# A change to a kernel

A Trainium2 kernel in raw Bass. Each change is traced through the code before it is run; then its result is given, and at the end why.

## The inputs

From the reference program:

~~~python
D_MODEL = 1024
BATCH = 1
SEQ = 256
DEPTH = 2
N_HEADS = 8
QK_NOPE_DIM = 128
QK_ROPE_DIM = 64
QK_DIM = QK_NOPE_DIM + QK_ROPE_DIM
V_HEAD_DIM = 128
Q_LORA_RANK = 384
KV_LORA_RANK = 256
ROPE_THETA = 10000.0
Q_BLOCK = 128
POOL_WINDOWS = (2, 4, 8, 16)
N_POOL_GROUPS = 4
POOL_GROUP_DIM = 128
POOL_DIM = N_POOL_GROUPS * POOL_GROUP_DIM
N_BRANCHES = 2
IN_DIM = POOL_DIM + Q_LORA_RANK + KV_LORA_RANK + QK_ROPE_DIM + N_BRANCHES * D_MODEL
SPLIT_POINTS = (POOL_DIM,
                POOL_DIM + Q_LORA_RANK,
                POOL_DIM + Q_LORA_RANK + KV_LORA_RANK,
                POOL_DIM + Q_LORA_RANK + KV_LORA_RANK + QK_ROPE_DIM)
D_FF = 2816
NORM_EPS = 1e-6
kernel_name = "macaron_gated_pool_mla_trunk"
_drawn_inputs = setup_inputs
def setup_inputs(seed: int = 0) -> dict:
    key = jax.random.key(seed)
    ks = jax.random.split(key, 24)
    f32 = jnp.float32
    def w(k, shape, fan_in):
        return jax.random.normal(k, shape, f32) * (fan_in ** -0.5)
    def gain(k, shape):
        return 1.0 + 0.02 * jax.random.normal(k, shape, f32)
    L, D = DEPTH, D_MODEL
    offsets = jax.random.randint(ks[1], (BATCH, 1), 0, 4096, dtype=jnp.int32)
    positions = offsets + jnp.arange(SEQ, dtype=jnp.int32)[None, :]
    return {
        "x": jax.random.normal(ks[0], (BATCH, SEQ, D), f32),
        "positions": positions,
        "norm_ffn1": gain(ks[2], (L, D)),
        "ffn1_up": w(ks[3], (L, D, 2 * D_FF), D),
        "ffn1_down": w(ks[4], (L, D_FF, D), D_FF),
        "norm_mix": gain(ks[5], (L, D)),
        "w_in": w(ks[6], (L, D, IN_DIM), D),
        "b_gate": 0.02 * jax.random.normal(ks[7], (L, N_BRANCHES * D), f32),
        "pool_maps": w(ks[8], (L, N_POOL_GROUPS, POOL_GROUP_DIM, POOL_GROUP_DIM), POOL_GROUP_DIM),
        "pool_scale": 1.0 + 0.1 * jax.random.normal(ks[9], (L, POOL_DIM), f32),
        "w_pool_proj": w(ks[10], (L, POOL_DIM, D), POOL_DIM),
        "q_latent_norm": gain(ks[11], (L, Q_LORA_RANK)),
        "w_uq": w(ks[12], (L, Q_LORA_RANK, N_HEADS * QK_DIM), Q_LORA_RANK),
        "kv_latent_norm": gain(ks[13], (L, KV_LORA_RANK)),
        "w_ukv": w(ks[14], (L, KV_LORA_RANK, N_HEADS * (QK_NOPE_DIM + V_HEAD_DIM)), KV_LORA_RANK),
        "w_attn_proj": w(ks[15], (L, N_HEADS * V_HEAD_DIM, D), N_HEADS * V_HEAD_DIM),
        "w_out": w(ks[16], (L, D, D), D),
        "norm_ffn2": gain(ks[17], (L, D)),
        "ffn2_up": w(ks[18], (L, D, 2 * D_FF), D),
        "ffn2_down": w(ks[19], (L, D_FF, D), D_FF),
        "final_norm": gain(ks[20], (D,)),
    }
def setup_inputs(seed=0):
    import zlib
    import numpy as np
    out = dict(_drawn_inputs(seed))
    spreads = {}
    factors = {'norm_ffn1': 4.667,
     'norm_mix': 4.07,
     'b_gate': 8.0,
     'q_latent_norm': 8.0,
     'kv_latent_norm': 8.0,
     'norm_ffn2': 5.67,
     'final_norm': 2.956}
    for name, (base, spread) in spreads.items():
        noise = np.random.default_rng([zlib.crc32(name.encode()), seed]).standard_normal(out[name].shape)
        drawn = base * np.exp(spread * noise) if base else spread * noise
        out[name] = __import__('jax').numpy.asarray(drawn.astype(out[name].dtype))
    for name, factor in factors.items():
        out[name] = (out[name] * factor).astype(out[name].dtype)
    return out
~~~

## The kernel

This version passes the check below. Parts that the changes do not touch are left out, as marked.

~~~python
import numpy as np
from contextlib import ExitStack
import concourse.bass as bass
from concourse import mybir
F32 = mybir.dt.float32
F32R = mybir.dt.float32r
I32 = mybir.dt.int32
ACT = mybir.ActivationFunctionType
ALU = mybir.AluOpType
AX = mybir.AxisListType
P = 128
S, D, DEPTH = 256, 1024, 2
TB = S // P
KD = D // P
HEADS, NOPE, ROPE, VD = 8, 128, 64, 128
QK = NOPE + ROPE
QR, KVR = 384, 256
WINDOWS = (2, 4, 8, 16)
PG = len(WINDOWS)
RAMP = max(WINDOWS)
POOL = PG * P
FF = 2816
EPS = 1e-6
THETA = 10000.0
SCALE = float(QK) ** -0.5
MASKED = -1e30
CH = 256
NCH = FF // CH
KCH = CH // P
GROUP = 2048
RING = 3
N512 = 512
PAIRS = HEADS // 2
C_POOL, C_Q, C_KV, C_GATE = 0, POOL, POOL + QR, POOL + QR + KVR + ROPE
KVW = KVR + ROPE
FFN_GROUPS = 3 * NCH
M_Q, M_KV, M_POOL, M_G0, M_G1, M_G2, M_MAPS, M_G3 = 0, 2, 4, 6, 8, 10, 12, 13
M_PAIR = 15
M_PP = M_PAIR + 2 * PAIRS
M_AP = M_PP + 2
M_WO = M_AP + 4
MIX_GROUPS = M_WO + 4
MIX0 = FFN_GROUPS
FFN2_0 = FFN_GROUPS + MIX_GROUPS
GROUPS = 2 * FFN_GROUPS + MIX_GROUPS
UPS = (NCH, 1, NCH - 1)
assert GROUPS % RING == 0 and FFN2_0 % RING == 0 and FFN_GROUPS % RING == 0
ROUND = 1.5 * 2.0 ** 23
TWO_PI = (6.28125, float(np.float32(0.0019350051879882812)), 3.0199159819344e-07)
PI_LOW = float(np.nextafter(np.float32(np.pi), np.float32(0)))
ROT_STEPS = 5 + TB + 2 * 8 + 6
QN, QRO, KN, VV = range(4)
PART_ORDER = [(p, part) for p in range(2) for part in (QN, QRO, KN, VV)]
PART_ORDER += [(2, QN), (2, QRO), (2, KN), (3, QN), (3, QRO), (2, VV), (3, KN), (3, VV)]
GU_BANK, TR_BANK = 4, 6
NORM_T_BANK = ((6, 7), (0, 2))
MERGE_T_BANK = ((6, 7), (3, 1))
def shape_constants():
    ident = np.eye(P, dtype=np.float32)
    causal = np.where(np.arange(P)[:, None] >= np.arange(P)[None, :], 0.0, MASKED).astype(np.float32)
    t = np.arange(S)
    window = np.zeros((S, PG, S), np.float32)
    inv_count = np.zeros((PG, S), np.float32)
    for g, w in enumerate(WINDOWS):
        inside = (t[:, None] <= t[None, :]) & (t[:, None] > t[None, :] - w)
        count = np.minimum(t + 1, w)
        window[:, g] = inside - np.eye(S) * count[None, :]
        inv_count[g] = np.float32(1.0) / count.astype(np.float32)
    window = np.concatenate([window[:P].reshape(P, -1), window[P:, :, P:].reshape(P, -1)], axis=1)
    half = ROPE // 2
    freq = np.float32(THETA) ** (-np.arange(0, ROPE, 2, dtype=np.float32) / np.float32(ROPE))
    freq = freq.astype(np.float32)
    quarter = np.float32(np.pi / 2)
    freq_f = np.tile(freq, 4)[:, None] * np.ones((1, S), np.float32)
    phase_f = np.repeat([quarter, quarter, 0, 0], half)[:, None] * np.ones((1, S), np.float32)
    sign_f = np.repeat([1, 1, -1, 1], half)[:, None] * np.ones((1, S), np.float32)
    freq_t = np.tile(freq, 4 * TB)[None] * np.ones((P, 1), np.float32)
    phase_t = np.tile(np.repeat([quarter, quarter, 0, 0], half), TB)[None] * np.ones((P, 1), np.float32)
    sign_t = np.tile(np.repeat([1, 1, -1, 1], half), TB)[None] * np.ones((P, 1), np.float32)
    rotary = np.stack([np.concatenate([a, b], axis=1) for a, b in
                       ((freq_f, freq_t), (phase_f, phase_t), (sign_f, sign_t))], axis=1)
    return {
        "c_ident": ident, "c_causal": causal, "c_window": window.astype(np.float32),
        "c_inv_count": np.ascontiguousarray(inv_count[None, :, :RAMP]), "c_rotary": rotary.astype(np.float32),
    }
class Event:
    def __init__(self, sem, per_layer, first=0):
        self.sem, self.per_layer, self.first = sem, per_layer, first
    def upto(self, layer, n):
        return layer * self.per_layer + (n + self.first)
def trunk(nc, x_in, positions, gains, ffn1_up, ffn1_down, w_in, b_gate, pool_maps, pool_scale,
          w_pool_proj, q_latent_norm, w_uq, kv_latent_norm, w_ukv, w_attn_proj, w_out,
          ffn2_up, ffn2_down, c_ident, c_causal, c_window, c_inv_count, c_rotary, out):
    with ExitStack() as ctx:
        def sb(name, shape, dt=F32):
            return ctx.enter_context(nc.sbuf_tensor(name, shape, dt))
        def sem(name):
            return ctx.enter_context(nc.semaphore(name))
        def event(name, per_layer, first=0):
            return Event(sem(name), per_layer, first)
# ... lines 101 to 118 left out
        gain = sb("gain", [P, D])
        lat_gain = sb("lat_gain", [P, QR + KVR])
        angle = sb("angle", [P, 2 * S])
        rot = sb("rot", [P, 2 * S])
        pscale = sb("pscale", [P, DEPTH, PG])
        stat = sb("stat", [P, 32])
        psum = ctx.enter_context(nc.psum_tensor("psum", [P, 8, N512], F32))
# ... lines 126 to 132 left out
        kvlat_s = xs[:, 1, 0:TB * 3 * P].rearrange("p (t n) -> p t n", t=TB)
        rot_a = xs[:, 1, 3 * S:3 * S + TB * ROPE].rearrange("p (t n) -> p t n", t=TB)
        rot_b = xs[:, 1, 3 * S + TB * ROPE:3 * S + 2 * TB * ROPE].rearrange("p (t n) -> p t n", t=TB)
        qlT, kvT, krT = latT[:, :, 0:3, :], latT[:, :, 3:5, :], latT[:, :, 5, :]
        rot_f = rot[:, 0:S]
        rot_t = rot[:, S:2 * S].rearrange("p (t c n) -> p t c n", t=TB, c=2)
        def pair(p, part):
            buf = (xT, pair1)[p % 2]
            return buf[:, :, 2 * part:2 * part + 2, :]
        NSQ, NMS, NRS = 0, 2, 4
        LSQ, LMS, LRS = 6, 10, 14
        SMX, SNM, SSUM, SINV = 18, 22, 26, 28
# ... lines 145 to 157 left out
        ROWS = (slice(0, S), slice(S, 2 * S), slice(2 * S, 2 * S + P), slice(2 * S + P, 3 * S))
# ... lines 159 to 171 left out
        QUARTERS = 2 * TB
# ... lines 173 to 184 left out
        hid_hi = event("hid_hi", 2 * NCH)
        hid_lo = event("hid_lo", 2 * NCH)
        y_done = event("y_done", 3 + 2 + 3)
        q_done, kv_done, xp_done = event("q_done", 1), event("kv_done", 1), event("xp_done", 1)
        lat_sq = event("lat_sq", 2 * TB)
        lat_ms = event("lat_ms", 2)
        lat_rstd, lat_scale = event("lat_rstd", 2), event("lat_scale", 2)
        lat_normed = event("lat_normed", 2)
        krot_step = event("krot_step", 4)
        lat_tr, lat_hi, lat_lo = event("lat_tr", 2 * TB), event("lat_hi", 2 * TB), event("lat_lo", 2 * TB)
        xp_hi, xp_lo = event("xp_hi", TB), event("xp_lo", TB)
        gate_done, gate_biased, gate_sig = event("gate_done", 4), event("gate_biased", 4 * TB), event("gate_sig", 4 * TB)
        pool_done, pool_scaled = event("pool_done", 1), event("pool_scaled", 2)
        pool_hi, pool_lo = event("pool_hi", 2), event("pool_lo", 2)
        part_done = event("part_done", 2 * PAIRS)
        rope_done = event("rope_done", PAIRS)
        part_hi, part_lo = event("part_hi", 4 * PAIRS), event("part_lo", 4 * PAIRS)
        score_done = event("score_done", PAIRS)
        max_done, bias_done, exp_done = event("max_done", PAIRS), event("bias_done", PAIRS), event("exp_done", PAIRS)
        inv_done, prob_done = event("inv_done", PAIRS), event("prob_done", PAIRS)
        prob_tr, prob_hi, prob_lo = event("prob_tr", PAIRS), event("prob_hi", PAIRS), event("prob_lo", PAIRS)
        pv_done, o_hi, o_lo = event("pv_done", PAIRS), event("o_hi", PAIRS), event("o_lo", PAIRS)
        a_done, a_gated = event("a_done", 2), event("a_gated", 2 * TB)
        b_done, b_gated, merged = event("b_done", 2), event("b_gated", 2 * TB), event("merged", 2 * TB)
        mrg_tr, mrg_hi, mrg_lo = event("mrg_tr", 2 * TB), event("mrg_hi", 2 * TB), event("mrg_lo", 2 * TB)
        ups, downs = (ffn1_up, ffn2_up), (ffn1_down, ffn2_down)
        def blk(t):
            return slice(t * P, (t + 1) * P)
        def flat(v, i):
            return v[:, i].rearrange("p a n -> p (a n)")
        def products(eng, L, ev, i, t, g):
            if t == 0:
                eng.wait_ge(ev.sem, ev.upto(L, i + 1))
            else:
                eng.wait_ge(w_used.sem, w_used.upto(L, g + 1))
        def quarter(s, h, t):
            return QUARTERS * (s - 1) + TB * h + t + 1
        def normed_count(s, t):
            return TB * (s - 1) + t + 1
        def half(h):
            return slice(h * N512, (h + 1) * N512)
        def part_count(p, part):
            return PART_ORDER.index((p, part)) + 1
        def y_ready(eng, L, s, h, t):
            n = TB * h + t
            if s != 2:
                g = FFN_GROUPS if s == 1 else GROUPS
                if n == 3:
                    eng.wait_ge(w_used.sem, w_used.upto(L, g))
                else:
                    eng.wait_ge(y_done.sem, y_done.upto(L, (0 if s == 1 else 5) + n + 1))
            elif t == 0:
                eng.wait_ge(y_done.sem, y_done.upto(L, 3 + h + 1))
            else:
                eng.wait_ge(w_used.sem, w_used.upto(L, MIX0 + M_WO + 2 * h + 2))
        def tr_view(bank):
            return psum[:, bank, :].rearrange("p (k n) -> p k n", k=4)
        def hid_cols(j):
            return slice(KCH * S, 2 * KCH * S) if isinstance(j, int) and j == NCH - 1 else slice(0, KCH * S)
        def gu_group(f, j):
            return f * FFN2_0 + (1 if isinstance(j, int) and j == 0 else 3 * j)
        def part_products(eng, L, p, part):
            products(eng, L, part_done, 2 * p + part // 2, part % 2, MIX0 + M_PAIR + 2 * p + part // 2)
        def banks(b):
            return psum[:, b:b + 2, :].rearrange("p b n -> p (b n)")
        def mix_source(m, L):
            def rows(w, a, k, c0, n):
                return w[L, a * P:(a + k) * P, c0:c0 + n].rearrange("(k p) n -> p k n", p=P)
# ... lines 253 to 263 left out
            if m < M_PP:
                p, kv = (m - M_PAIR) // 2, (m - M_PAIR) % 2
                return rows(w_ukv, 0, 2, p * N512, N512) if kv else rows(w_uq, 0, 3, p * 2 * QK, 2 * QK)
            if m < M_AP:
                return rows(w_pool_proj, 0, 4, (m - M_PP) * N512, N512)
            if m < M_WO:
                i = m - M_AP
                return rows(w_attn_proj, 4 * (i // 2), 4, (i % 2) * N512, N512)
            i = m - M_WO
            return rows(w_out, 4 * (i % 2), 4, (i // 2) * N512, N512)
        def split_pieces(m):
            if m is None or m < M_PAIR or m >= M_PP or (m - M_PAIR) % 2:
                n = GROUP
                if m is not None:
                    k, w = {M_Q: (4, QR), M_KV: (4, KVW), M_MAPS: (PG, P)}.get(m if m != 1 and m != 3 else m - 1, (4, N512))
                    if M_PAIR <= m < M_PP:
                        k = 2
                    n = k * w
                return [(lambda s: s[:, 0:n], lambda s: s[:, 0:n])]
            def dst(a, b):
                return lambda s: s[:, 0:3 * N512].rearrange("p (k h n) -> p k h n", k=3, n=P)[:, :, 2:4, a:b]
            def src(a, b):
                return lambda s: s[:, 0:6 * QK].rearrange("p (k h n) -> p k h n", k=3, h=2)[:, :, :, a:b]
            h = ROPE // 2
            return [(lambda s: s[:, 0:3 * N512].rearrange("p (k h n) -> p k h n", k=3, n=P)[:, :, 0:2, :], src(0, NOPE)),
                    (dst(0, 2 * h), src(NOPE, QK)),
                    (dst(2 * h, 3 * h), src(NOPE + h, QK)),
                    (dst(3 * h, 4 * h), src(NOPE, NOPE + h))]
        block = ctx.enter_context(nc.Block())
        @block.sync
        def _(sp):
            def load(L, q, r, src, dst=None):
                if dst is None:
                    k, n = src.shape[1:]
                    dst = raw[:, r, 0:k * n].rearrange("p (k n) -> p k n", k=k)
                sp.wait_ge(w_lo_done.sem, w_lo_done.upto(L, RING * q + r + 1 - RING))
                sp.sem_inc(loads_begun, 1)
                sp.dma_start(dst, src).then_inc(raw_landed[r], 16)
            def load_up(L, f, q, r, j, a):
                src = ups[f][L, a * 4 * P:(a + 1) * 4 * P, :].rearrange("(k p) (u n) -> p k u n", p=P, u=2)
                dst = raw[:, r, :].rearrange("p (k u n) -> p k u n", k=4, u=2)
                load(L, q, r, src[:, :, 0, bass.ds(j * CH, CH)], dst[:, :, 0, :])
                sp.dma_start(dst[:, :, 1, :], src[:, :, 1, bass.ds(j * CH, CH)]).then_inc(raw_landed[r], 16)
            def load_down(L, f, q, r, j):
                load(L, q, r, downs[f][L, bass.ds(j * CH, CH), :].rearrange("(k p) n -> p k n", p=P))
            def ffn(L, f):
                q0 = f * FFN2_0 // RING
                load_up(L, f, q0, 0, 0, 0)
                load_up(L, f, q0, 1, 0, 1)
                with nc.sync.Fori(1, NCH) as j:
                    load_up(L, f, q0 + j - 1, 2, j, 0)
                    load_up(L, f, q0 + j, 0, j, 1)
                    load_down(L, f, q0 + j, 1, j - 1)
                load_down(L, f, q0 + NCH - 1, 2, NCH - 1)
            with nc.sync.Fori(0, DEPTH) as L:
                ffn(L, 0)
                for m in range(MIX_GROUPS):
                    load(L, (MIX0 + m) // RING, m % RING, mix_source(m, L))
                ffn(L, 1)
            out_v = out.rearrange("b (t p) d -> p (b t) d", p=P)
            for t in range(TB):
                sp.wait_ge(out_rows, t + 1)
                sp.dma_start(out_v[:, t], xs[:, t, :]).then_inc(out_landed, 16)
            sp.wait_ge(out_landed, 16 * TB)
        @block.gpsimd
        def _(pool):
            def broadcast(dst, src, landed):
                return pool.dma_start(dst, src.to_broadcast(list(dst.shape))).then_inc(landed, 16)
            pool.memset(half_neg[:, :], -0.5).then_inc(exponent_set, 1)
            pool.memset(neg_one[:, :], -1.0).then_inc(exponent_set, 1)
            def load_tables():
                pool.wait_ge(raw_landed[1], 32)
                pool.dma_start(rotary, c_rotary).then_inc(pos_landed, 16)
                pool.dma_start(pos_row_i, positions[0:1, :].to_broadcast([P, S])).then_inc(pos_landed, 16)
                with nc.allow_non_contiguous_dma(reason="256 positions"):
                    pool.dma_start(pos_col_i[:, :], positions.rearrange("b (t p) -> p (b t)", p=P)).then_inc(pos_landed, 16)
                pool.dma_start(causal_f, c_causal).then_inc(const_landed, 16)
                pool.dma_start(window_f, c_window).then_inc(const_landed, 16)
                broadcast(inv_count[:, :], c_inv_count, const_landed)
                with nc.allow_non_contiguous_dma(reason="1024 scales"):
                    pool.dma_start(pscale[:, :, :], pool_scale.rearrange("l (g p) -> p l g", p=P)).then_inc(const_landed, 16)
            def rsqrt(dst, src, width, done):
                return pool.tensor_tensor(dst, src, half_neg[:, 0:width], ALU.pow).then_inc(done.sem, 1)
            def norm_rsqrt(L, s):
                for t in range(TB):
                    pool.wait_ge(ms_done.sem, ms_done.upto(L, TB * s + t + 1))
                    rsqrt(stat[:, NRS + t:NRS + t + 1], stat[:, NMS + t:NMS + t + 1], 1, rstd_done)
            step = [0]
            def rot_op(ins):
                step[0] += 1
                ins.then_inc(rot_step, 1)
                pool.wait_ge(rot_step, step[0])
            def scalar(dst, a, c0, op0, c1=None, op1=None):
                if op1 is None:
                    rot_op(pool.tensor_scalar(dst, a, c0, None, op0))
                else:
                    rot_op(pool.tensor_scalar(dst, a, c0, c1, op0, op1))
            def tensor(dst, a, b, op):
                rot_op(pool.tensor_tensor(dst, a, b, op))
# ... lines 363 to 386 left out
            def normalise(L, p):
                row, st = scores[:, p % 2, :], stat2[:, p % 2, :]
                pool.wait_ge(exp_done.sem, exp_done.upto(L, p + 1))
                pool.tensor_tensor(st[:, 12:16], st[:, 8:12], neg_one[:, :], ALU.pow).then_inc(inv_done.sem, 1)
                pool.wait_ge(inv_done.sem, inv_done.upto(L, p + 1))
                for cols, i, n in ((slice(0, 2 * S), 12, S), (slice(2 * S, 3 * S), 14, P)):
                    v = row[:, cols].rearrange("p (h n) -> p h n", h=2)
                    last = pool.tensor_tensor(v, v, st[:, i:i + 2].unsqueeze(2).to_broadcast([P, 2, n]), ALU.mult)
                last.then_inc(prob_done.sem, 1)
            def gained(h, t):
                pool.tensor_tensor(xs[:, t, half(h)], x[:, t, half(h)], gain[:, half(h)],
                                   ALU.mult).then_inc(normed[h].sem, 1)
            def second_half(L, s):
                pool.wait_ge(gain_landed, (L * 3 + s) * 16)
                for t in range(TB):
                    pool.wait_ge(x_ready.sem, x_ready.upto(L, quarter(s, 1, t)))
                    gained(1, t)
            def next_gain(L, s):
                for h in range(2):
                    pool.wait_ge(normed[h].sem, normed[h].upto(L, normed_count(s, TB - 1)))
                broadcast(gain[:, :], gains[bass.ds(L * 3 + s + 1, 1), :], gain_landed)
# ... lines 408 to 444 left out
        def _(act):
            def split(L, q, r, m=None, twos=0):
                per_layer = GROUPS // RING + 2 * UPS[r]
                act.wait_ge(raw_landed[r], (L * per_layer + q + 1 + twos) * 16)
                act.wait_ge(w_used.sem, w_used.upto(L, RING * q + r + 1 - RING))
                for dst, src in split_pieces(m):
                    last = act.activation(dst(w_hi[:, r, :]), src(raw[:, r, :]), ACT.Copy)
                last.then_inc(w_hi_done.sem, 1)
            def split_mix(L, m):
                if m < MIX_GROUPS:
                    split(L, (MIX0 + m) // RING, m % RING, m, UPS[m % RING])
                else:
                    r = m - MIX_GROUPS
                    split(L, FFN2_0 // RING, r, None, UPS[r] + 1)
            def high(L, after, n, dst, src, done):
                act.wait_ge(after.sem, after.upto(L, n))
                act.activation(dst, src, ACT.Copy).then_inc(done.sem, 1)
            def squares(L, s):
                for t in range(TB):
                    act.wait_ge(x_ready.sem, x_ready.upto(L, quarter(s, 1, t)))
                    if t:
                        act.wait_ge(sq_done.sem, sq_done.upto(L, TB * s + t))
                    act.activation(square_junk, x[:, t, :], ACT.Square,
                                   accum_out=stat[:, NSQ + t:NSQ + t + 1]).then_inc(sq_done.sem, 1)
            def norm(L, s, h):
                for t in range(TB):
                    high(L, norm_tr, quarter(s, h, t), xT[:, 0, 4 * h:4 * h + 4, blk(t)],
                         tr_view(NORM_T_BANK[h][t]), norm_hi)
            def rstd(t):
                return stat[:, NRS + t:NRS + t + 1]
            def silu(L, f, j):
                if isinstance(j, int) and j == 0:
                    act.wait_ge(rstd_done.sem, rstd_done.upto(L, 2 * TB * f + TB))
                for t in range(TB):
                    products(act, L, gu_done, f * NCH + j, t, gu_group(f, j))
                    act.activation(silu_sb[:, t, :], psum[:, GU_BANK + t, 0:CH], ACT.Silu,
                                   scale=rstd(t)).then_inc(silu_done.sem, 1)
            def hidden(L, f, j):
                high(L, hid_tr, f * NCH + j + 1, small_T[:, 0, hid_cols(j)], psum[:, TR_BANK, :], hid_hi)
# ... lines 484 to 502 left out
            def operands(L, p, which):
                for part in which:
                    src = psum[:, 2 + part, :]
                    if part == QRO:
                        high(L, rope_done, p + 1, flat(pair(p, part), 0), src, part_hi)
                        continue
                    if part == VV and p >= 2:
                        act.wait_ge(pv_done.sem, pv_done.upto(L, p - 1))
                    part_products(act, L, p, part)
                    act.activation(flat(pair(p, part), 0), src, ACT.Copy).then_inc(part_hi.sem, 1)
            def softmax(L, p):
                row = scores[:, p % 2, :]
                st = stat2[:, p % 2, :]
                act.wait_ge(bias_done.sem, bias_done.upto(L, p + 1))
                for i, (cols, bank) in enumerate(zip(ROWS, (6, 6, 7, 7))):
                    n = cols.stop - cols.start
                    src = psum[:, bank, (i % 2) * n:(i % 2 + 1) * n]
                    last = act.activation(row[:, cols], src, ACT.Exp, scale=SCALE,
                                          bias=st[:, 4 + i:5 + i], accum_out=st[:, 8 + i:9 + i])
                last.then_inc(exp_done.sem, 1)
            def probs(L, p):
                high(L, prob_tr, p + 1, small_T[:, 0, 0:3 * S], banks(0)[:, 0:3 * S], prob_hi)
            def heads_out(L, p):
                high(L, pv_done, p + 1, flat(oT[:, :, 2 * p:2 * p + 2, :], 0), psum[:, 0, :], o_hi)
            def gate(L, c):
                for t in range(TB):
                    g = gates[:, t, c * N512:(c + 1) * N512]
                    act.wait_ge(gate_biased.sem, gate_biased.upto(L, TB * c + t + 1))
                    act.activation(g, g, ACT.Sigmoid).then_inc(gate_sig.sem, 1)
            def latent_squares(L, i):
                done, m, bank, dst, n = ((q_done, M_Q, 4, qlat_s, QR), (kv_done, M_KV, 2, kvlat_s, KVR))[i]
                for t in range(TB):
                    products(act, L, done, 0, t, MIX0 + m + 1)
                    act.wait_ge(rstd_done.sem, rstd_done.upto(L, TB + t + 1))
                    c = LSQ + 2 * i + t
                    act.activation(dst[:, t, 0:n], psum[:, bank + t, 0:n], ACT.Square, scale=rstd(t),
                                   accum_out=stat[:, c:c + 1]).then_inc(lat_sq.sem, 1)
            def latent(L, i):
                for t in range(TB):
                    high(L, lat_tr, 2 * i + t + 1, latT[:, 0, 3 * i:3 * i + 3, blk(t)],
                         psum[:, (4, 2)[i] + t, 0:3 * P].rearrange("p (k n) -> p k n", k=3), lat_hi)
# ... lines 544 to 618 left out
            def merge_norm(L, h):
                for t in range(TB):
                    high(L, mrg_tr, TB * h + t + 1, xT[:, 0, 4 * h:4 * h + 4, blk(t)],
                         tr_view(MERGE_T_BANK[h][t]), mrg_hi)
            act.dma_start(ident[:, :], c_ident).then_inc(ident_landed, 16)
            act.dma_start(x[:, 0, :], x_in[0, blk(0), :]).then_inc(x_landed[0], 16)
            act.dma_start(gain[:, :], gains[0:1, :].to_broadcast([P, D])).then_inc(gain0_landed, 16)
            act.dma_start(x[:, 1, :], x_in[0, blk(1), :]).then_inc(x_landed[1], 16)
            act.wait_ge(exponent_set, 1)
# ... lines 628 to 649 left out
        def _(dve):
            def mul_add(dst, a, c, b):
                return dve.scalar_tensor_tensor(out=dst, in0=a, scalar=c, in1=b, op0=ALU.mult, op1=ALU.add)
            def times(dst, a, b):
                return dve.tensor_tensor(dst, a, b, ALU.mult)
            def minus(dst, a, b):
                return dve.tensor_tensor(dst, a, b, ALU.subtract)
            def split(L, q, r, m=None):
                dve.wait_ge(w_hi_done.sem, w_hi_done.upto(L, RING * q + r + 1))
                for dst, src in split_pieces(m):
                    last = minus(dst(w_lo[:, r, :]), src(raw[:, r, :]), dst(w_hi[:, r, :].bitcast(F32)))
                last.then_inc(w_lo_done.sem, 1)
            def split_mix(L, m):
                if m < MIX_GROUPS:
                    split(L, (MIX0 + m) // RING, m % RING, m)
                else:
                    split(L, FFN2_0 // RING, m - MIX_GROUPS)
            def low(L, high_done, n, dst, src, hi, done):
                dve.wait_ge(high_done.sem, high_done.upto(L, n))
                minus(dst, src, hi.bitcast(F32)).then_inc(done.sem, 1)
            def update(L, s, h, t):
                y_ready(dve, L, s, h, t)
                bank = 2 * t + h
                mul_add(x[:, t, half(h)], psum[:, bank, :], 1.0 if s == 2 else 0.5,
                        x[:, t, half(h)]).then_inc(x_ready.sem, 1)
                if h == 0:
                    dve.wait_ge(x_ready.sem, x_ready.upto(L, quarter(s, h, t)))
                    gained(t)
            def gained(t):
                times(xs[:, t, half(0)], x[:, t, half(0)], gain[:, half(0)]).then_inc(normed[0].sem, 1)
            def mean_squares(L, s):
                for t in range(TB):
                    dve.wait_ge(sq_done.sem, sq_done.upto(L, TB * s + t + 1))
                    dve.tensor_scalar(stat[:, NMS + t:NMS + t + 1], stat[:, NSQ + t:NSQ + t + 1], 1.0 / D, EPS,
                                      ALU.mult, ALU.add).then_inc(ms_done.sem, 1)
            def norm_low(L, s, h, t):
                low(L, norm_hi, quarter(s, h, t), xT[:, 1, 4 * h:4 * h + 4, blk(t)],
                    tr_view(NORM_T_BANK[h][t]), xT[:, 0, 4 * h:4 * h + 4, blk(t)], norm_lo)
            def rstd(t):
                return stat[:, NRS + t:NRS + t + 1]
# ... lines 690 to 716 left out
            def hidden_product(L, f, j):
                for t in range(TB):
                    n = (f * NCH + j) * TB + t + 1
                    dve.wait_ge(silu_done.sem, silu_done.upto(L, n))
                    dve.scalar_tensor_tensor(out=act_sb[:, t, :], in0=psum[:, GU_BANK + t, CH:2 * CH], scalar=rstd(t),
                                             in1=silu_sb[:, t, :], op0=ALU.mult, op1=ALU.mult).then_inc(act_done.sem, 1)
            def hidden(L, f, j):
                low(L, hid_hi, f * NCH + j + 1, small_T[:, 1, hid_cols(j)], psum[:, TR_BANK, :],
                    small_T[:, 0, hid_cols(j)], hid_lo)
# ... lines 726 to 743 left out
            def gate(L, c):
                for t in range(TB):
                    g = gates[:, t, c * N512:(c + 1) * N512]
                    dve.wait_ge(bias_landed, (L + 1) * 16 * TB)
                    products(dve, L, gate_done, c, t, MIX0 + (M_G0, M_G1, M_G2, M_G3)[c] + 1)
                    mul_add(g, psum[:, t, :], rstd(t), g).then_inc(gate_biased.sem, 1)
            def latent_norm(L, i):
                bank, dst, n, g0 = ((4, qlat_s, QR, 0), (2, kvlat_s, KVR, QR))[i]
                dve.wait_ge(lat_scale.sem, lat_scale.upto(L, i + 1))
                dve.wait_ge(latg_landed, (L + 1) * 32)
                for t in range(TB):
                    c = LRS + 2 * i + t
                    last = dve.scalar_tensor_tensor(out=dst[:, t, 0:n], in0=psum[:, bank + t, 0:n],
                                                    scalar=stat[:, c:c + 1], in1=lat_gain[:, g0:g0 + n],
                                                    op0=ALU.mult, op1=ALU.mult)
                last.then_inc(lat_normed.sem, 1)
            def latent_mean_squares(L, i):
                n = (QR, KVR)[i]
                dve.wait_ge(lat_sq.sem, lat_sq.upto(L, 2 * i + 2))
                dve.tensor_scalar(stat[:, LMS + 2 * i:LMS + 2 * i + 2], stat[:, LSQ + 2 * i:LSQ + 2 * i + 2],
                                  1.0 / n, EPS, ALU.mult, ALU.add).then_inc(lat_ms.sem, 1)
            def rotate_key(L):
                h = ROPE // 2
                k = kvlat_s[:, :, KVR:KVR + ROPE]
                for t in range(TB):
                    last = dve.tensor_scalar(k[:, t, :], psum[:, 2 + t, KVR:KVR + ROPE], rstd(t), None, ALU.mult)
                last.then_inc(krot_step.sem, 1)
                dve.wait_ge(krot_step.sem, krot_step.upto(L, 1))
                dve.wait_ge(rotary_ready.sem, rotary_ready.upto(L, 1))
                times(rot_a, k, rot_t[:, :, 0, :])
                times(rot_b[:, :, 0:h], k[:, :, h:], rot_t[:, :, 1, 0:h])
                times(rot_b[:, :, h:], k[:, :, 0:h], rot_t[:, :, 1, h:]).then_inc(krot_step.sem, 1)
                dve.wait_ge(krot_step.sem, krot_step.upto(L, 2))
                for i in range(2):
                    dve.tensor_tensor(kvlat_s[:, :, KVR + i * ROPE:KVR + (i + 1) * ROPE], rot_a, rot_b,
                                      ALU.add).then_inc(krot_step.sem, 1)
            def latent(L, i):
                for t in range(TB):
                    low(L, lat_hi, 2 * i + t + 1, latT[:, 1, 3 * i:3 * i + 3, blk(t)],
                        psum[:, (4, 2)[i] + t, 0:3 * P].rearrange("p (k n) -> p k n", k=3),
                        latT[:, 0, 3 * i:3 * i + 3, blk(t)], lat_lo)
            def pool_scale_rows(L, i):
                products(dve, L, pool_done, 0, i, MIX0 + M_MAPS)
                src = banks(6)
                if i == 0:
                    sums, means = (v.rearrange("p (g n) -> p g n", g=PG) for v in (src, tmp))
                    times(means[:, :, 0:RAMP], sums[:, :, 0:RAMP], inv_count[:, :, :])
                    last = times(means[:, :, RAMP:], sums[:, :, RAMP:],
                                 inv_count[:, :, RAMP - 1:RAMP].to_broadcast([P, PG, S - RAMP]))
                else:
                    scale = pscale[:, bass.ds(L, 1), :].rearrange("p l g -> p (l g)")
                    last = dve.tensor_tensor(tmp.rearrange("p (g n) -> p g n", g=PG),
                                             src.rearrange("p (g n) -> p g n", g=PG),
                                             scale.unsqueeze(2).to_broadcast([P, PG, S]), ALU.mult)
                last.then_inc(pool_scaled.sem, 1)
            def pool_low(L, i):
                dst = (poolT, mixT)[i]
                low(L, pool_hi, i + 1, flat(dst, 1), tmp, flat(dst, 0), pool_lo)
            def operands(L, p, which):
                for part in which:
                    src = psum[:, 2 + part, :]
                    if part == QRO:
                        part_products(dve, L, p, part)
                        both = src.rearrange("p (h n) -> p h n", h=2)
                        times(both, both, rot_f.unsqueeze(1).to_broadcast([P, 2, S])).then_inc(rope_done.sem, 1)
                    low(L, part_hi, part_count(p, part), flat(pair(p, part), 1), src, flat(pair(p, part), 0), part_lo)
            def maxima(L, p):
                st = stat2[:, p % 2, :]
                two = lambda v: v.rearrange("p (h n) -> p h n", h=2)
                dve.wait_ge(score_done.sem, score_done.upto(L, p + 1))
                dve.tensor_reduce(st[:, 0:2], two(psum[:, 6, :]), AX.X, ALU.max)
                dve.tensor_reduce(st[:, 2:4], two(psum[:, 7, 0:S]), AX.X, ALU.max).then_inc(max_done.sem, 1)
                dve.wait_ge(max_done.sem, max_done.upto(L, p + 1))
                dve.tensor_scalar(st[:, 4:8], st[:, 0:4], -SCALE, None, ALU.mult).then_inc(bias_done.sem, 1)
            def probs(L, p):
                low(L, prob_hi, p + 1, small_T[:, 1, 0:3 * S], banks(0)[:, 0:3 * S], small_T[:, 0, 0:3 * S], prob_lo)
            def heads_out(L, p):
                o = oT[:, :, 2 * p:2 * p + 2, :]
                low(L, o_hi, p + 1, flat(o, 1), psum[:, 0, :], flat(o, 0), o_lo)
            def gate_a(L, n):
                for t in range(TB):
                    g = gates[:, t, n * N512:(n + 1) * N512]
                    products(dve, L, a_done, n, t, MIX0 + M_PP + n)
                    times(g, g, psum[:, 2 + 2 * n + t, :]).then_inc(a_gated.sem, 1)
            def gate_b(L, n):
                for t in range(TB):
                    cols = slice(n * N512, (n + 1) * N512)
                    products(dve, L, b_done, n, t, MIX0 + M_AP + 2 + n)
                    times(xs[:, t, cols], gates[:, t, D + n * N512:D + (n + 1) * N512],
                          psum[:, 2 + 2 * n + t, :]).then_inc(b_gated.sem, 1)
                    dve.wait_ge(b_gated.sem, b_gated.upto(L, TB * n + t + 1))
                    dve.tensor_tensor(xs[:, t, cols], xs[:, t, cols], gates[:, t, cols], ALU.add).then_inc(merged.sem, 1)
            def merge_low(L, h, t):
                low(L, mrg_hi, TB * h + t + 1, xT[:, 1, 4 * h:4 * h + 4, blk(t)],
                    tr_view(MERGE_T_BANK[h][t]), xT[:, 0, 4 * h:4 * h + 4, blk(t)], mrg_lo)
# ... lines 839 to 952 left out
        def _(pe):
            def passes(dst, a_hi, a_lo, b_hi, b_lo, first, last):
                nc.tensor.matmul(dst, a_hi, b_hi, start=first, stop=False)
                nc.tensor.matmul(dst, a_hi, b_lo, start=False, stop=False)
                return nc.tensor.matmul(dst, a_lo, b_hi, start=False, stop=last)
            def wait(ev, L, n):
                pe.wait_ge(ev.sem, ev.upto(L, n))
            def weights(L, q, r):
                wait(w_lo_done, L, RING * q + r + 1)
                return w_hi[:, r, :], w_lo[:, r, :]
            def mix_weights(L, m):
                return weights(L, (MIX0 + m) // RING, m % RING)
            def tiles(dst, src, count, done=None):
                for k in range(count):
                    last = nc.tensor.transpose(dst[:, k * P:(k + 1) * P], src[:, k * P:(k + 1) * P], ident[:, :])
                if done is not None:
                    last.then_inc(done.sem, 1)
                return last
            def turn_norm(L, s, h, t):
                wait(normed[h], L, normed_count(s, t))
                tiles(psum[:, NORM_T_BANK[h][t], :], xs[:, t, half(h)], 4, norm_tr)
            def turn_merged(L, h, t):
                wait(merged, L, TB * h + t + 1)
                tiles(psum[:, MERGE_T_BANK[h][t], :], xs[:, t, half(h)], 4, mrg_tr)
# ... lines 977 to 991 left out
            def first_product(L, s, w0, w1, width, bank, done, halfway=None):
                def first_half(t):
                    if t == 1:
                        turn_norm(L, s, 1, 0)
                    wait(norm_lo, L, quarter(s, 0, t))
                w = w0()
                project(w, width, bank, 0, xT, 2, before=first_half, halfway=halfway)
                turn_norm(L, s, 1, 1)
                w = w1()
                project(w, width, bank, 1, xT, 2, done, before=lambda t: wait(norm_lo, L, quarter(s, 1, t)))
            def turn_hidden(L, f, j):
                for t in range(TB):
                    wait(act_done, L, (f * NCH + j) * TB + t + 1)
                    for k in range(KCH):
                        last = nc.tensor.transpose(psum[:, TR_BANK, k * S + t * P:k * S + (t + 1) * P],
                                                   act_sb[:, t, k * P:(k + 1) * P], ident[:, :])
                last.then_inc(hid_tr.sem, 1)
            def down(L, f, q, r, j, between=None):
# ... lines 1010 to 1014 left out
                for i, (t, n) in enumerate(order):
                    if i and between is not None:
                        between(i)
                    for k in range(KCH):
                        cols = slice(k * D + n * N512, k * D + (n + 1) * N512)
                        tile = slice(at + k * S + t * P, at + k * S + (t + 1) * P)
                        last = passes(psum[:, 2 * t + n, :], small_T[:, 0, tile], small_T[:, 1, tile],
                                      hi[:, cols], lo[:, cols], first=(first and k == 0),
                                      last=(final and k == KCH - 1))
                    if final and i < 3:
                        last.then_inc(y_done.sem, 1)
                last.then_inc(w_used.sem, 1)
            def ffn(L, f):
                q0 = f * FFN2_0 // RING
                gu = (GU_BANK, GU_BANK + 1)
                if f == 0:
                    def first_weights():
                        wait(w_lo_half, L, 1)
                        return w_hi[:, 0, :], w_lo[:, 0, :]
                    first_product(L, 0, first_weights, lambda: weights(L, 0, 1), N512, gu, gu_done,
                                  halfway=lambda: weights(L, 0, 0))
                else:
                    first_product(L, 2, lambda: weights(L, q0, 0), lambda: weights(L, q0, 1), N512, gu, gu_done)
                def chunk(j, between=None):
                    w = weights(L, q0 + j - 1, 2)
                    project(w, N512, gu, 0, xT, 2,
                            before=lambda t: wait(act_done, L, (f * NCH + j - 1) * TB + t + 1))
                    turn_hidden(L, f, j - 1)
                    project(weights(L, q0 + j, 0), N512, gu, 1, xT, 2, gu_done)
                    down(L, f, q0 + j, 1, j - 1, between)
                def turn_last(i):
                    if i == 2:
                        turn_hidden(L, f, NCH - 1)
                def turn_next(i):
                    if i == 3:
                        turn_norm(L, 2 * f + 1, 0, 0)
                chunk(1)
                with nc.tensor.Fori(2, NCH - 1) as j:
                    chunk(j)
                chunk(NCH - 1, turn_last)
                down(L, f, q0 + NCH - 1, 2, NCH - 1, turn_next)
                turn_norm(L, 2 * f + 1, 0, 1)
            def free(L, p, part):
                if p:
                    wait(part_lo, L, part_count(p - 1, part))
            def pair_queries(L, p):
                hi, lo = mix_weights(L, M_PAIR + 2 * p)
                for part, tile0 in ((QN, 0), (QRO, 2)):
                    free(L, p, part)
                    for i in range(2):
                        for k in range(3):
                            cols = slice(k * N512 + (tile0 + i) * P, k * N512 + (tile0 + i + 1) * P)
                            last = passes(psum[:, 2 + part, i * S:(i + 1) * S], hi[:, cols], lo[:, cols],
                                          qlT[:, 0, k, :], qlT[:, 1, k, :], first=(k == 0), last=(k == 2))
                    if part == QN:
                        last.then_inc(part_done.sem, 1)
                last.then_inc(w_used.sem, 1)
            def pair_keys(L, p):
                hi, lo = mix_weights(L, M_PAIR + 2 * p + 1)
                free(L, p, KN)
                for i in range(2):
                    for k in range(2):
                        cols = slice(k * N512 + i * 2 * P, k * N512 + i * 2 * P + P)
                        last = passes(psum[:, 2 + KN, i * S:(i + 1) * S], hi[:, cols], lo[:, cols],
                                      kvT[:, 0, k, :], kvT[:, 1, k, :], first=(k == 0), last=(k == 1))
                last.then_inc(part_done.sem, 1)
                free(L, p, VV)
                def values(w, k):
                    return w[:, k * N512:(k + 1) * N512].rearrange("p (h c n) -> p h c n", h=2, c=2)[:, :, 1, :]
# ... lines 1084 to 1089 left out
            def pair_scores(L, p):
# ... lines 1091 to 1093 left out
                else:
                    wait(pool_scaled, L, 2)
                q, qr, k = pair(p, QN), pair(p, QRO), pair(p, KN)
                for t, bank, n in ((1, 6, S), (0, 7, P)):
                    for i in range(2):
# ... lines 1099 to 1105 left out
            def turn_probs(L, p):
                wait(prob_done, L, p + 1)
                if p:
                    wait(o_lo, L, p)
                row = scores[:, p % 2, :]
                for i in range(2):
                    for dst, src in ((psum[:, 0, i * S:i * S + P], 2 * S + i * P),
                                     (psum[:, 0, i * S + P:(i + 1) * S], i * S),
                                     (psum[:, 1, i * P:(i + 1) * P], i * S + P)):
                        last = nc.tensor.transpose(dst, row[:, src:src + P], ident[:, :])
                last.then_inc(prob_tr.sem, 1)
            def pair_values(L, p):
                wait(prob_lo, L, p + 1)
                wait(part_lo, L, part_count(p, VV))
                v = pair(p, VV)
                for i in range(2):
                    c = slice(i * P, (i + 1) * P)
                    passes(psum[:, 0, i * S:(i + 1) * S], v[:, 0, 0, c], v[:, 1, 0, c],
                           small_T[:, 0, i * S:(i + 1) * S], small_T[:, 1, i * S:(i + 1) * S], first=True, last=False)
                    late = slice(2 * S + i * P, 2 * S + (i + 1) * P)
                    last = passes(psum[:, 0, i * S + P:(i + 1) * S], v[:, 0, 1, c], v[:, 1, 1, c],
                                  small_T[:, 0, late], small_T[:, 1, late], first=False, last=True)
                last.then_inc(pv_done.sem, 1)
            def latent(L, i):
                bank, src = ((4, qlat_s), (2, kvlat_s))[i]
                wait(lat_normed, L, i + 1)
                if i:
                    wait(krot_step, L, 4)
                for t in range(TB):
                    tiles(psum[:, bank + t, :], src[:, t, :], 3, lat_tr)
            def window_sums(L):
                wait(xp_lo, L, TB)
                for g in range(PG):
                    dst = psum[:, 6 + g // 2, (g % 2) * S:(g % 2 + 1) * S]
                    c = slice(g * P, (g + 1) * P)
                    early, late = window[:, g * S:(g + 1) * S], window[:, PG * S + g * P:PG * S + (g + 1) * P]
                    for i in range(2):
                        nc.tensor.matmul(dst, xpt[:, i, 0, c], early, start=(i == 0), stop=False)
                    for i in range(2):
                        last = nc.tensor.matmul(dst[:, P:], xpt[:, i, 1, c], late, start=False, stop=(i == 1))
                last.then_inc(pool_done.sem, 1)
            def pool_mix(L):
                hi, lo = mix_weights(L, M_MAPS)
                wait(pool_lo, L, 1)
                for g in range(PG):
                    c = slice(g * P, (g + 1) * P)
                    last = passes(psum[:, 6 + g // 2, (g % 2) * S:(g % 2 + 1) * S], hi[:, c], lo[:, c],
                                  poolT[:, 0, g, :], poolT[:, 1, g, :], first=True, last=True)
                last.then_inc(w_used.sem, 1)
            def gate(L, c, m):
                def free(t):
                    if c:
                        wait(gate_biased, L, TB * (c - 1) + t + 1)
                project(mix_weights(L, m), N512, (0, 1), 0, xT, 2, before=free)
                project(mix_weights(L, m + 1), N512, (0, 1), 1, xT, 2, gate_done)
            def mixer(L):
# ... lines 1162 to 1191 left out
                w = mix_weights(L, M_PP)
                wait(part_lo, L, part_count(3, QRO))
                wait(pool_lo, L, 2)
                project(w, N512, (2, 3), 0, mixT, 1, a_done, before=lambda t: pair_values(L, 1) if t else None)
# ... lines 1196 to 1209 left out
                w = mix_weights(L, M_AP + 2)
                wait(o_lo, L, PAIRS)
                project(w, N512, (2, 3), 1, oT, 2, b_done)
                project(mix_weights(L, M_AP + 3), N512, (4, 5), 1, oT, 2, b_done,
                        before=lambda t: turn_merged(L, 0, 0) if t else None)
                turn_merged(L, 0, 1)
                def merged_first(t):
                    if t:
                        turn_merged(L, 1, 0)
                    wait(mrg_lo, L, t + 1)
# ... lines 1220 to 1222 left out
                w = mix_weights(L, M_WO + 1)
                project(w, N512, (0, 2), 1, xT, 2, y_done, before=lambda t: wait(mrg_lo, L, TB + t + 1))
                project(mix_weights(L, M_WO + 2), N512, (1, 3), 0, xT, 2)
                project(mix_weights(L, M_WO + 3), N512, (1, 3), 1, xT, 2, y_done,
# ... lines 1227 to 1236 left out
_CONSTANTS = ("c_ident", "c_causal", "c_window", "c_inv_count", "c_rotary")
_INS = ("ffn1_up", "ffn1_down", "w_in", "b_gate", "pool_maps", "pool_scale", "w_pool_proj", "q_latent_norm",
        "w_uq", "kv_latent_norm", "w_ukv", "w_attn_proj", "w_out", "ffn2_up", "ffn2_down")
def kernel(**inputs):
# ... lines 1241 to 1248 left out
    args = [nc.dram_tensor(name + "_dram", arrays[name].shape, mybir.dt.from_np(arrays[name].dtype),
                           kind="ExternalInput").ap() for name in names]
    out = nc.dram_tensor("out_dram", arrays["x"].shape, F32, kind="ExternalOutput").ap()
# ... lines 1252 to 1255 left out
~~~

## The check

Each version is built for the chip and then run in the instruction-level simulator with its race detector on. The run must end, and the outputs must be finite and agree with the reference within bounds. A version can fail by a data race, a semaphore race, a deadlock, NaN or inf, wrong values, a read of memory that it has not written, or a refusal by the build. The simulator fills memory that was never written with NaN and refuses most reads of bytes that still belong to an earlier tile.

## Change 1, to the kernel above

~~~diff
--- before.py
+++ after.py
@@ -33,6 +33,7 @@
 PAIRS = HEADS // 2
 C_POOL, C_Q, C_KV, C_GATE = 0, POOL, POOL + QR, POOL + QR + KVR + ROPE
 KVW = KVR + ROPE
+QW = 2 * QK
 FFN_GROUPS = 3 * NCH
 M_Q, M_KV, M_POOL, M_G0, M_G1, M_G2, M_MAPS, M_G3 = 0, 2, 4, 6, 8, 10, 12, 13
 M_PAIR = 15
@@ -73,7 +74,7 @@
     quarter = np.float32(np.pi / 2)
     freq_f = np.tile(freq, 4)[:, None] * np.ones((1, S), np.float32)
     phase_f = np.repeat([quarter, quarter, 0, 0], half)[:, None] * np.ones((1, S), np.float32)
-    sign_f = np.repeat([1, 1, -1, 1], half)[:, None] * np.ones((1, S), np.float32)
+    sign_f = np.repeat([1, 1, 1, -1], half)[:, None] * np.ones((1, S), np.float32)
     freq_t = np.tile(freq, 4 * TB)[None] * np.ones((P, 1), np.float32)
     phase_t = np.tile(np.repeat([quarter, quarter, 0, 0], half), TB)[None] * np.ones((P, 1), np.float32)
     sign_t = np.tile(np.repeat([1, 1, -1, 1], half), TB)[None] * np.ones((P, 1), np.float32)
@@ -197,7 +198,7 @@
         pool_done, pool_scaled = event("pool_done", 1), event("pool_scaled", 2)
         pool_hi, pool_lo = event("pool_hi", 2), event("pool_lo", 2)
         part_done = event("part_done", 2 * PAIRS)
-        rope_done = event("rope_done", PAIRS)
+        rope_done, rope_read = event("rope_done", PAIRS), event("rope_read", 2 * PAIRS)
         part_hi, part_lo = event("part_hi", 4 * PAIRS), event("part_lo", 4 * PAIRS)
         score_done = event("score_done", PAIRS)
         max_done, bias_done, exp_done = event("max_done", PAIRS), event("bias_done", PAIRS), event("exp_done", PAIRS)
@@ -280,15 +281,12 @@
                         k = 2
                     n = k * w
                 return [(lambda s: s[:, 0:n], lambda s: s[:, 0:n])]
-            def dst(a, b):
-                return lambda s: s[:, 0:3 * N512].rearrange("p (k h n) -> p k h n", k=3, n=P)[:, :, 2:4, a:b]
             def src(a, b):
                 return lambda s: s[:, 0:6 * QK].rearrange("p (k h n) -> p k h n", k=3, h=2)[:, :, :, a:b]
-            h = ROPE // 2
-            return [(lambda s: s[:, 0:3 * N512].rearrange("p (k h n) -> p k h n", k=3, n=P)[:, :, 0:2, :], src(0, NOPE)),
-                    (dst(0, 2 * h), src(NOPE, QK)),
-                    (dst(2 * h, 3 * h), src(NOPE + h, QK)),
-                    (dst(3 * h, 4 * h), src(NOPE, NOPE + h))]
+            def dst(a, n):
+                return lambda s: s[:, 0:3 * QW].rearrange("p (k n) -> p k n", k=3)[:, :, a:a + 2 * n].rearrange(
+                    "p k (h n) -> p k h n", h=2)
+            return [(dst(0, NOPE), src(0, NOPE)), (dst(2 * NOPE, ROPE), src(NOPE, QK))]
         block = ctx.enter_context(nc.Block())
         @block.sync
         def _(sp):
@@ -774,9 +772,12 @@
                 times(rot_b[:, :, 0:h], k[:, :, h:], rot_t[:, :, 1, 0:h])
                 times(rot_b[:, :, h:], k[:, :, 0:h], rot_t[:, :, 1, h:]).then_inc(krot_step.sem, 1)
                 dve.wait_ge(krot_step.sem, krot_step.upto(L, 2))
+                dve.tensor_tensor(k, rot_a, rot_b, ALU.add).then_inc(krot_step.sem, 1)
                 for i in range(2):
-                    dve.tensor_tensor(kvlat_s[:, :, KVR + i * ROPE:KVR + (i + 1) * ROPE], rot_a, rot_b,
-                                      ALU.add).then_inc(krot_step.sem, 1)
+                    c = KVR + ROPE + i * h
+                    last = dve.tensor_tensor(kvlat_s[:, :, c:c + h], rot_a[:, :, (1 - i) * h:(2 - i) * h],
+                                             rot_b[:, :, (1 - i) * h:(2 - i) * h], ALU.add)
+                last.then_inc(krot_step.sem, 1)
             def latent(L, i):
                 for t in range(TB):
                     low(L, lat_hi, 2 * i + t + 1, latT[:, 1, 3 * i:3 * i + 3, blk(t)],
@@ -804,8 +805,13 @@
                     src = psum[:, 2 + part, :]
                     if part == QRO:
                         part_products(dve, L, p, part)
-                        both = src.rearrange("p (h n) -> p h n", h=2)
-                        times(both, both, rot_f.unsqueeze(1).to_broadcast([P, 2, S])).then_inc(rope_done.sem, 1)
+                        h0, h1, cos, sin = slice(0, ROPE), slice(ROPE, P), rot_f[0:ROPE, :], rot_f[ROPE:P, :]
+                        times(src[h0, S:2 * S], src[h1, 0:S], cos)
+                        times(src[h1, S:2 * S], src[h1, 0:S], sin).then_inc(rope_read.sem, 1)
+                        dve.wait_ge(rope_read.sem, rope_read.upto(L, 2 * p + 1))
+                        times(src[h1, 0:S], src[h0, 0:S], sin).then_inc(rope_read.sem, 1)
+                        dve.wait_ge(rope_read.sem, rope_read.upto(L, 2 * p + 2))
+                        times(src[h0, 0:S], src[h0, 0:S], cos).then_inc(rope_done.sem, 1)
                     low(L, part_hi, part_count(p, part), flat(pair(p, part), 1), src, flat(pair(p, part), 0), part_lo)
             def maxima(L, p):
                 st = stat2[:, p % 2, :]
@@ -1059,11 +1065,11 @@
                     wait(part_lo, L, part_count(p - 1, part))
             def pair_queries(L, p):
                 hi, lo = mix_weights(L, M_PAIR + 2 * p)
-                for part, tile0 in ((QN, 0), (QRO, 2)):
+                for part, tile0, count in ((QN, 0, 2), (QRO, 2, 1)):
                     free(L, p, part)
-                    for i in range(2):
+                    for i in range(count):
                         for k in range(3):
-                            cols = slice(k * N512 + (tile0 + i) * P, k * N512 + (tile0 + i + 1) * P)
+                            cols = slice(k * QW + (tile0 + i) * P, k * QW + (tile0 + i + 1) * P)
                             last = passes(psum[:, 2 + part, i * S:(i + 1) * S], hi[:, cols], lo[:, cols],
                                           qlT[:, 0, k, :], qlT[:, 1, k, :], first=(k == 0), last=(k == 2))
                     if part == QN:
~~~

### Trace

1. Hunks in order.
- `QW = 2 * QK` = 384.
- `sign_f` becomes `[1, 1, 1, -1]`; it feeds `rot_f`, partitions 64..127.
- New event `rope_read`, 8 per layer.
- `split_pieces`: query groups get two pieces, row width 384, in `w_hi`/`w_lo`.
- `rotate_key`: one add into `k`, two half adds into `kvlat_s` columns 320..383; `krot_step`.
- DVE `operands`, QRO: four `times` on bank 3 with partition halves `h0`, `h1`.
- `pair_queries`: QRO gets one tile; columns step by `QW`.

2. Weight layout. `src` views `raw[:, 0:1152]` as k=3, h=2, n=192. `dst(0, 128)` takes columns 0..255 of each 384-wide row, shape [P,3,2,128], matching `src(0, 128)`. `dst(256, 64)` takes 256..383, shape [P,3,2,64], matching `src(128, 192)`. Every column of 0..1151 is written by ACT `split` and by DVE `split`, which uses the same views. PE reads `k*384 + (tile0+i)*128`: QN k=0 gives 0..127 and 128..255; QRO k=0 gives 256..383, k=1 640..767, k=2 1024..1151. All lie within the written range. The QRO tile holds head 0's rope in columns 0..63 and head 1's in 64..127, so bank 3, columns 0..255, has head 0 on partitions 0..63 and head 1 on 64..127. The two removed pieces carried no waits; `last.then_inc` still sits on the last piece.

3. PE counts. QN still raises `part_done` once, and the single QRO tile ends in `w_used`. DVE `part_products` for QRO: `i = 2p`, `t = 1`, wait `w_used >= upto(L, MIX0 + 15 + 2p + 1)`; p=0 gives 49, p=3 gives 55. The matmuls now write only columns 0..255. Does anything read columns 256..511 before a write? The first two `times` write `src[h0, S:2S]` and `src[h1, S:2S]`, all 128 partitions, and read only columns 0..255. ACT `high` reads the bank after `rope_done`. The whole bank is fresh by then.

4. `rope_read` values. Two increments per pair, four pairs, 8 per layer, equal to the declared count. L=0, p=0 waits 1 then 2; p=2 waits 5, 6; L=1, p=3 waits 15, 16. DVE alone increments it, on an in-order queue, and each wait sits before the next increment is issued, so each value is reached by exactly one instruction. One extra semaphore is small against the 256 on the core, of which some are reserved.

5. Hazards among the four `times`, called A to D.
- A reads h1×0:S, writes h0×S:2S.
- B reads h1×0:S, writes h1×S:2S, increments.
- C, after the wait on B, reads h0×0:S and overwrites h1×0:S. A also read that region and has no increment of its own; it precedes B on the DVE queue, which the Trainium skill ("PSUM — Partial Sum Buffer") calls strict FIFO, so the wait on B covers it.
- D, after the wait on C, reads and writes h0×0:S in place, which C read. The second wait closes this.
No instruction reads what another of the four wrote. `rope_done` on D follows A to C. ACT reads bank 3 after `rope_done`, DVE `low` after `part_hi`, and the next pair's PE write after `free` on `part_lo` of QRO for p−1. No two engines overlap on bank 3.

6. Legality of the partition-shifted operands. A: in0 PSUM from partition 64, in1 SBUF `cos` from 0, output PSUM from 0. C: in0 PSUM from 0, `sin` from 64, output from 64. Each has one PSUM tensor input and a 4-byte PSUM write. The Trainium skill ("VectorE: DVE Perf Modes") says the compiler compares the start partitions of the SBUF inputs of `tensor_tensor`, and that the hang needs two SBUF inputs in different quadrants; each of these has one SBUF input. Its hold model treats inputs and outputs with differing start quadrants as running instructions. All starts are 0 or 64 with 64 partitions, quadrant aligned. The two PSUM sides of A and C are disjoint in partitions, so no partial overlap arises. In B and D input, table and output share a start. The cited rules are met by all four.

7. `rotate_key` counts. Increments: after the scaling (1), after the `rot_b` products (2), after `k = rot_a + rot_b` (3), after the last half add (4). This equals `event("krot_step", 4)`, and PE waits for 4. The write to `k` (columns 256..319) follows the wait for 2, which covers the three `times` that read `k`. Half adds with h=32: i=0 writes 320..351 from `[32:64]`, i=1 writes 352..383 from `[0:32]`. Row width is 384, so 383 is the last column. The three adds write disjoint columns and only read `rot_a`, `rot_b`. Value 4 comes from the last add, with the i=0 add ahead of it in the FIFO. All operands start at partition 0.

8. The arithmetic. From `rot_t` signs `[1,1,-1,1]`: `rot_a = [k1 c, k2 c]`, `rot_b = [-k2 s, k1 s]`, so kr1 = k1c − k2s and kr2 = k2c + k1s. After the transpose `krT` rows are [kr1, kr2, kr2, kr1]. `rot_f` rows are now [c, c, +s, −s]. Head 0, columns 0..255: D gives partitions 0..63 = [q1c, q2c], C gives 64..127 = [q1s, −q2s]. Head 1, columns 256..511: A gives [q1c, q2c], B gives [q1s, −q2s], both from head 1's rows. Contraction over 128 partitions: q1c·kr1 + q2c·kr2 + q1s·kr2 − q2s·kr1 = (q1c − q2s)·kr1 + (q2c + q1s)·kr2. The old form had query rows [q1c, q2c, −q2s, q1s] against [kr1, kr2, kr1, kr2], which sums to the same expression. The head-to-column assignment is also the old one. The table multiplies along the free axis by query position, [64, 256] against [64, 256].

9. The sign table. The angles behind `rot_f` are built from `c_rotary` in `rotary_angles`, and the rope matmul is in `pair_scores`; both are left out. The printed constants give `sign_f` as an array multiplied out per partition, of unchanged shape, and `sign_t` is untouched, consistent with step 8.

10. PSUM written-bits. The QRO group starts with `first=(k == 0)` for every pair, clearing bank 3's bits on all four quadrants and overwriting columns 0..255. Columns 256..511 keep clear bits and DVE data. The printed later matmul groups on bank 3 from `passes` open with `start=first`; `project` is left out. Clear bits lead to an overwrite, so no stale sum is added there.

11. Weighing. Layout, counts, ordering and algebra all close. The riskiest new access is C's overwrite of `src[h1, 0:S]`, read by A and B, closed by `dve.wait_ge(rope_read.sem, rope_read.upto(L, 2 * p + 1))`. The remaining exposure is a build refusal of the shifted partitions in A and C, which the cited rule on SBUF inputs does not reach, and below it a race report on A's read. The forecast is a pass.

Verdict before the run: it passes the check (chance of passing: 80 in 100).

### Result

The version passed the check. It also gave the right result on a Trainium2 chip.

## Why change 1 passed

A near version failed with a data race:

~~~text
RaceCondition: Single-core race (core 0)
WRITE(psum) without proper synchronization with prior op READ(psum) which is DVE instruction #141, but this WRITE is only synchronized with DVE instructions through #136.
Prior Instruction I-2022 : DVE TensorTensor out=[dt.float32@psum_set+263936:[[4096, 64], [1, 256]]] in=[dt.float32@psum_set+263680:[[4096, 64], [1, 256]], dt.float32@rot_set+32768:[[512, 64], [1, 256]]] op=AluOpType.mult 
Current Instruction I-2023 : DVE TensorTensor out=[dt.float32@psum_set+263680:[[4096, 64], [1, 256]]] in=[dt.float32@psum_set+1536:[[4096, 64], [1, 256]], dt.float32@rot_set+32768:[[512, 64], [1, 256]]] op=AluOpType.mult 
~~~

From that version to this one:

~~~diff
--- before.py
+++ after.py
@@ -199,5 +199,5 @@
         pool_hi, pool_lo = event("pool_hi", 2), event("pool_lo", 2)
         part_done = event("part_done", 2 * PAIRS)
-        rope_done = event("rope_done", PAIRS)
+        rope_done, rope_read = event("rope_done", PAIRS), event("rope_read", 2 * PAIRS)
         part_hi, part_lo = event("part_hi", 4 * PAIRS), event("part_lo", 4 * PAIRS)
         score_done = event("score_done", PAIRS)
@@ -808,6 +808,8 @@
                         h0, h1, cos, sin = slice(0, ROPE), slice(ROPE, P), rot_f[0:ROPE, :], rot_f[ROPE:P, :]
                         times(src[h0, S:2 * S], src[h1, 0:S], cos)
-                        times(src[h1, S:2 * S], src[h1, 0:S], sin)
-                        times(src[h1, 0:S], src[h0, 0:S], sin)
+                        times(src[h1, S:2 * S], src[h1, 0:S], sin).then_inc(rope_read.sem, 1)
+                        dve.wait_ge(rope_read.sem, rope_read.upto(L, 2 * p + 1))
+                        times(src[h1, 0:S], src[h0, 0:S], sin).then_inc(rope_read.sem, 1)
+                        dve.wait_ge(rope_read.sem, rope_read.upto(L, 2 * p + 2))
                         times(src[h0, 0:S], src[h0, 0:S], cos).then_inc(rope_done.sem, 1)
                     low(L, part_hi, part_count(p, part), flat(pair(p, part), 1), src, flat(pair(p, part), 0), part_lo)
~~~

The QRO product now fills only columns 0:S of bank 3, both heads stacked on partitions, and four DVE `times` rearrange it in place. The third overwrites `src[h1, 0:S]`, which the first two read; the fourth overwrites `src[h0, 0:S]`, which the third reads. `dve.wait_ge(rope_read.sem, rope_read.upto(L, 2 * p + 1))` and its `2 * p + 2` twin order them.

The near version had neither wait. In its message I-2022 reads `psum_set+263680`, which is 64 × 4096 + 3 × 512, i.e. `src[h1, 0:S]`, and writes 256 elements further on: `times(src[h1, S:2 * S], src[h1, 0:S], sin)`. I-2023 writes that same start from `psum_set+1536`, `src[h0, 0:S]`: the third `times`. The write was synchronized only through #136; the read was #141.

The rule comes from the message: for the race detector, a write over an earlier read like this one, both on DVE, needs a wait or an explicit drain, and queue order alone does not count. The Trainium skill ("VectorE: DVE Perf Modes") measures only read-after-write as stale, and its hold model, a model only, would hold I-2023 because its PSUM input starts in a different quadrant. Harm on a chip is therefore unclear (not run). The second wait's removal alone is not run.

The trace in hindsight. The forecast was right. Step 5 decided it: it found both write-after-read pairs and named the `rope_read` waits, and the near version's race is exactly B against C. The pass settles step 11's two open doubts: the shifted partitions of A and C built and ran correctly on the chip, and the wait on B covered A's read without a report. Step 9 rested on left-out `rotary_angles` and `pair_scores`, step 10 partly on `project`; the correct outputs support both. Step 5 credited A's cover to the wait on B together with queue order; this fits the message, which counts a write as synchronized with all DVE instructions through a given one.

To carry over. When a change splits one in-place DVE op into several that shuffle regions of one buffer, list each write against the earlier reads of those bytes and find a semaphore wait or an explicit drain between them; the race detector does not accept order on the DVE queue alone.
